# A change to a kernel

A Trainium2 kernel in raw Bass. Each change is traced through the code before it is run; then its result is given, and at the end why.

## The inputs

From the reference program:

~~~python
D_MODEL = 1024
BATCH = 1
SEQ = 512
DEPTH = 2
ATTN_HEADS = 8
HEAD_DIM = 64
ATTN_WIDTH = ATTN_HEADS * HEAD_DIM
DILATED_PATTERNS = ((128, 1), (512, 4), (2048, 16))
REL_BUCKETS = 32
REL_MAX_DISTANCE = 1024
SSD_HEADS = 16
SSD_HEADDIM = 64
SSD_INNER = SSD_HEADS * SSD_HEADDIM
SSD_GROUPS = 2
SSD_STATE = 128
SSD_XBC = SSD_INNER + 2 * SSD_GROUPS * SSD_STATE
SSD_CONV = 7
SSD_CHUNK = 128
SC_WIDTH = 512
SC_CONV = 3
MIX_WIDTH = ATTN_WIDTH + SSD_INNER + SC_WIDTH
N_IN = 3 * ATTN_WIDTH + SSD_INNER + SSD_XBC + 2 * SSD_HEADS + 3 * SC_WIDTH
D_FF = 2816
FFN_CONV = 3
EPS = 1e-6
NEG_INF = -1e30
kernel_name = "hybrid_dilated_ssd_shortconv_encoder"
_drawn_inputs = setup_inputs
def setup_inputs(seed: int = 0) -> dict:
    key = jax.random.key(seed)
    ks = jax.random.split(key, 24)
    nrm = lambda k, shape: jax.random.normal(k, shape, jnp.float32)
    dt0 = jnp.exp(jax.random.uniform(ks[8], (DEPTH, 2, SSD_HEADS), jnp.float32,
                                     math.log(1e-3), math.log(1e-1)))
    return {
        "x": nrm(ks[0], (BATCH, SEQ, D_MODEL)),
        "rel_table": 0.5 * nrm(ks[1], (REL_BUCKETS, ATTN_HEADS)),
        "norm1_g": 1.0 + 0.1 * nrm(ks[2], (DEPTH, D_MODEL)),
        "w_in": nrm(ks[3], (DEPTH, D_MODEL, N_IN)) * D_MODEL ** -0.5,
        "q_norm_g": 1.0 + 0.1 * nrm(ks[4], (DEPTH, HEAD_DIM)),
        "k_norm_g": 1.0 + 0.1 * nrm(ks[5], (DEPTH, HEAD_DIM)),
        "ssd_conv_w": nrm(ks[6], (DEPTH, SSD_CONV, SSD_XBC)) * SSD_CONV ** -0.5,
        "ssd_conv_b": 0.01 * nrm(ks[7], (DEPTH, SSD_XBC)),
        "ssd_dt_bias": dt0 + jnp.log(-jnp.expm1(-dt0)),
        "ssd_a_log": jnp.log(jax.random.uniform(ks[9], (DEPTH, 2, SSD_HEADS), jnp.float32, 1.0, 16.0)),
        "ssd_d": 1.0 + 0.1 * nrm(ks[10], (DEPTH, SSD_HEADS)),
        "ssd_norm_g": 1.0 + 0.1 * nrm(ks[11], (DEPTH, SSD_INNER)),
        "sc_conv_w": nrm(ks[12], (DEPTH, SC_CONV, SC_WIDTH)) * SC_CONV ** -0.5,
        "sc_conv_b": 0.01 * nrm(ks[13], (DEPTH, SC_WIDTH)),
        "w_out": nrm(ks[14], (DEPTH, MIX_WIDTH, D_MODEL)) * MIX_WIDTH ** -0.5,
        "norm2_g": 1.0 + 0.1 * nrm(ks[15], (DEPTH, D_MODEL)),
        "ffn_w_up": nrm(ks[16], (DEPTH, D_MODEL, 2 * D_FF)) * D_MODEL ** -0.5,
        "ffn_conv_w": nrm(ks[17], (DEPTH, FFN_CONV, 2 * D_FF)) * FFN_CONV ** -0.5,
        "ffn_conv_b": 0.01 * nrm(ks[18], (DEPTH, 2 * D_FF)),
        "ffn_w_down": nrm(ks[19], (DEPTH, D_FF, D_MODEL)) * D_FF ** -0.5,
    }
def setup_inputs(seed=0):
    import zlib
    import numpy as np
    out = dict(_drawn_inputs(seed))
    spreads = {}
    factors = {'q_norm_g': 6.744,
     'k_norm_g': 5.996,
     'ssd_conv_b': 3.958,
     'sc_conv_b': 8.0,
     'ffn_conv_b': 6.478}
    for name, (base, spread) in spreads.items():
        noise = np.random.default_rng([zlib.crc32(name.encode()), seed]).standard_normal(out[name].shape)
        drawn = base * np.exp(spread * noise) if base else spread * noise
        out[name] = __import__('jax').numpy.asarray(drawn.astype(out[name].dtype))
    for name, factor in factors.items():
        out[name] = (out[name] * factor).astype(out[name].dtype)
    return out
~~~

## The kernel

This version passes the check below. Parts that the changes do not touch are left out, as marked.

~~~python
import math
from contextlib import ExitStack
import numpy as np
import concourse.bass as bass
from concourse import mybir
F32, F32R = mybir.dt.float32, mybir.dt.float32r
ACT, ALU = mybir.ActivationFunctionType, mybir.AluOpType
P = 128
D_MODEL, SEQ, DEPTH = 1024, 512, 2
HEADS, HEAD_DIM = 8, 64
PATTERNS = ((128, 1), (512, 4), (2048, 16))
BUCKETS, MAX_DISTANCE = 32, 1024
SSD_HEADS, SSD_GROUPS = 16, 2
# ... lines 14 to 18 left out
CHUNK = KT * P
FF_T = D_FF // P
DOWN_C = -(-FF_T // KT)
# ... lines 22 to 39 left out
XBC_ORDER = (8, 9, 10, 11, 0, 1, 2, 3, 4, 5, 6, 7)
CHUNKS = ([("qk", n) for n in range(8)] + [("dt", 0)] + [("v", j) for j in range(4)] + [("xbc", n) for n in XBC_ORDER]
          + [("sc", j) for j in range(12)] + [("z", t) for t in range(8)] + [("o1", m) for m in range(8)]
          + [("o2", m) for m in range(8)] + [("up", j) for j in range(2 * FF_T)] + [("dn", i) for i in range(DOWN_C * KT)])
NCH = len(CHUNKS)
POS = {c: i for i, c in enumerate(CHUNKS)}
SLOTS = CHUNKS[POS["sc", 0]:POS["o2", 0]]
TILES = ([("qk", n) for n in range(8)] + [("dt", 0)] + [("xbc", n) for n in XBC_ORDER] + [("sc", j) for j in range(12)]
         + [("z", t) for t in range(8)] + [("o1", m) for m in range(8)] + [("o2", h) for h in range(16)] + [("up", j) for j in range(2 * FF_T)] + [("down", m) for m in range(KT)])
def _tile_banks():
# ... lines 50 to 56 stand in the diff
        used[last] += 1
    return place, used
TILE_BANK, BANK_USES = _tile_banks()
XBC_BANK7 = sum(TILE_BANK["xbc", n][0] == 7 for n in XBC_ORDER)
UNITS = 4 * HEADS
PAIRS = UNITS // 2
BLOCKS_BEFORE = [11 * (p + 1) // 2 for p in range(PAIRS)]
LAST_PAIR = {n: min(p for p in range(PAIRS) if BLOCKS_BEFORE[p] >= KT * n) for n in range(1, 12)}
def head_of(u):
    return 2 * (u // 8) + u % 2, u % 8 // 2
# ... lines 67 to 72 stand in the diff
        self.handle, self.per, self.now = handle, per, now
    def at(self, k):
        return self.handle, self.now[0] * self.per + k
class Steps:
    def __init__(self, eng, sem):
        self.eng, self.sem, self.n = eng, sem, 0
    def __call__(self, ins):
        ins.then_inc(self.sem, 1)
        self.n += 1
        self.eng.wait_ge(self.sem, self.n)
def build_trunk(nc, a):
    ctx = ExitStack()
    now = [0]
    def sb(name, shape, dt=F32):
        return ctx.enter_context(nc.sbuf_tensor(f"sb_{name}", shape, dt))
    def region(name, kb, *parts):
        found = {}
        for n, at, shape, dt in parts:
            assert at * 1024 + 4 * math.prod(shape[1:]) <= kb * 1024, n
            with ExitStack() as st:
                if at:
                    st.enter_context(nc.sbuf_tensor(f"pad_{n}", [P, int(at * 256)], F32))
# ... lines 95 to 97 left out
    def sem(name, per=0):
        return Count(ctx.enter_context(nc.semaphore(name)), per, now)
# ... lines 100 to 105 left out
    W = sb("w_raw", [P, 2, CHUNK])
    WHI = sb("w_hi", [P, 2, CHUNK], F32R)
    WLO = sb("w_lo", [P, 2, CHUNK], F32R)
# ... lines 109 to 150 left out
    XT, SIN, BT, CS, EA, CB, E = (rm[n] for n in ("x_tok", "s_in", "b_tok", "cs", "exp_cs", "cb", "e"))
    HEAD_E = (E[:, 0, :, :], E[:, 1, :, :], SQ[:, :, :])
    SCC, CX, SCA, SCP, Z = (rm[n] for n in ("sc_c", "sc_cx", "sc_acc", "sc_prod", "z"))
# ... lines 154 to 160 left out
    BANK = ctx.enter_context(nc.psum_tensor("banks", [P, 8, SEQ], F32))
    def bank(i):
        return BANK[:, i, :]
    scratch = nc.dram_tensor("bias_rows", [HEADS, COPIES, REL], F32).ap()
    con_landed, setup_landed = sem("con_landed"), sem("setup_landed")
    gains_landed, par_landed = sem("gains_landed"), sem("par_landed")
    x_landed = [sem(f"x_landed{i}") for i in range(4)]
    x_stored = sem("x_stored")
    sel_done, eps_done = sem("sel_done"), sem("eps_done")
    bias_mm, bias_row = sem("bias_mm"), sem("bias_row")
    bias_stored = sem("bias_stored")
    bias_landed = [sem(f"bias_landed{i}", 32) for i in range(4)]
    w_landed = [sem("w_landed0"), sem("w_landed1")]
    w_hi, w_lo, w_used = sem("w_hi", NCH), sem("w_lo", NCH), sem("w_used", NCH)
    evac = {b: sem(f"evac{b}", BANK_USES[b]) for b in BANK_USES}
    dve_step = sem("dve_step")
    sq_done, sq_added, ss_done = sem("sq_done", 16), sem("sq_added", 14), sem("ss_done", 4)
    ln_done, root_done, square_done = sem("ln_done", 4), sem("root_done", 4), sem("square_done", 1)
    n_hi, n_lo = sem("n_hi", 16), sem("n_lo", 16)
    y_sq, y_tree, y_hi, y_lo = sem("y_sq", 8), sem("y_tree", 4), sem("y_hi", 8), sem("y_lo", 8)
    x_part, x_added, o2_first = sem("x_part", 8), sem("x_added", 8), sem("o2_first", 8)
    qk_sq, qk_ss, qk_ln, qk_root, qk_norm = (sem(n, 8) for n in ("qk_sq_done", "qk_ss", "qk_ln", "qk_root", "qk_norm"))
    qk_high, qk_low = sem("qk_high", 8), sem("qk_low", 8)
    dt_row, r_col = sem("dt_row", 1), sem("r_col", 1)
    xbc_scaled, up_scaled, sca_scaled = sem("xbc_scaled", 12), sem("up_scaled", 2 * FF_T), sem("sca_scaled", 4)
    v_copied = sem("v_copied", 4)
    tap_first, tap_done, silu_done = sem("tap_first", 12), sem("tap_done", 12 * 5), sem("silu_done", 3)
    cx_tap, sca_done, sc_hi, sc_lo = sem("cx_tap", 4), sem("sca_done", 8), sem("sc_hi_done", 4), sem("sc_lo_done", 4)
    at_qk, at_neg, at_exp, at_p = (sem(n, UNITS) for n in ("at_qk", "at_neg", "at_exp", "at_p"))
    at_tr, at_ptc = sem("at_tr", UNITS), sem("at_ptc", UNITS)
    at_pv, at_hi, at_lo = sem("at_pv", UNITS), sem("at_hi", 4), sem("at_lo", 4)
    dt_tr, dt_x, dt_e, dt_w, dt_ln, a_exp, dt_done, lndt_done, da_done = (
        sem(n, 1) for n in ("dt_tr", "dt_x", "dt_e", "dt_w", "dt_ln", "a_exp", "dt_done", "lndt_done", "da_done"))
    cs_mm, cs_row, cs_hi, cs_lo, cs_tr, cs_col, dec_mm, dec_exp, ws_done = (
# ... lines 195 to 202 stand in the diff
    def head_e(h):
        return HEAD_E[h % 8 % 3]
    def par(col, n=1):
        return PAR[:, now[0], col:col + n]
    def column(d, h):
# ... lines 208 to 213 left out
    def _(sp):
# ... lines 215 to 224 left out
        def load(pos, src, row, n=CHUNK):
            g = now[0] * NCH + pos
            if g >= 2:
                sp.wait_ge(w_lo.handle, g - 1)
            sp.dma_start(W[:, g % 2, 0:n], src[row, :, 0:n]).then_inc(w_landed[g % 2].handle, 16)
        for layer in range(DEPTH):
            now[0] = layer
            for pos, (kind, i) in enumerate(CHUNKS):
                if kind == "dt":
                    g = layer * NCH + pos
                    sp.wait_ge(w_lo.handle, g - 1)
                    sp.dma_start(W[:, g % 2, 0:512].rearrange("p (a n) -> p a n", a=2),
                                 a["w_dt"][2 * layer:2 * layer + 2, :, :].rearrange("a p n -> p a n"))\
                        .then_inc(w_landed[g % 2].handle, 16)
                elif kind in ("o1", "o2"):
                    load(pos, a["w_out"], layer * 2 * KT + OUT_ORDER.index((i, int(kind[1]) - 1)))
                elif kind == "up":
                    load(pos, a["w_up"], layer * 2 * FF_T + i)
                elif kind == "dn":
                    last = i % DOWN_C == DOWN_C - 1
                    load(pos, a["w_down"], layer * DOWN_C * KT + i, (FF_T - (DOWN_C - 1) * KT) * P if last else CHUNK)
                else:
                    first = {"qk": C_QK, "v": C_V, "xbc": C_XBC, "z": C_Z, "sc": C_SC}[kind]
                    load(pos, a["w_in"], layer * C_DT + first + i)
                if layer == 0 and (kind, i) == ("qk", 0):
# ... lines 250 to 252 left out
                if layer == 0 and (kind, i) == ("qk", 1):
# ... lines 254 to 257 left out
                if (kind, i) == ("v", 2):
                    if layer == 0:
# ... lines 260 to 263 left out
                for h in range(4, HEADS):
                    if kind == "xbc" and XBC_ORDER.index(i) == 2 + BLOCKS_BEFORE[4 * (h // 2 - 1) - 2] // KT:
# ... lines 266 to 268 left out
        for m in range(KT):
            b, k = TILE_BANK["down", m]
            sp.wait_ge(*evac[b].at(k + 1))
            sp.dma_start(out_rows[:, m, :], X[:, m, :]).then_inc(x_stored.handle, 16)
        sp.wait_ge(x_stored.handle, 16 * KT)
    @block.gpsimd
    def _(pool):
        g = nc.gpsimd
        def w_low(n):
            pool.wait_ge(w_hi.handle, n + 1)
# ... lines 279 to 284 stand in the diff
            pool.wait_ge(*y_sq.at(4 * grp + 4))
            g.tensor_tensor(SQS[:, 0:2, :], SQS[:, 0:2, :], SQS[:, 2:4, :], ALU.add).then_inc(y_tree.handle, 1)
            pool.wait_ge(*y_tree.at(2 * grp + 1))
            g.tensor_tensor(SQS[:, 0, :], SQS[:, 0, :], SQS[:, 1, :], ALU.add).then_inc(y_tree.handle, 1)
        def scale_states(n):
# ... lines 290 to 296 left out
            g.tensor_tensor(SQ[:, j % 2, :].rearrange("p (h e) -> p h e", e=64), XT[:, c, :].rearrange("p (h e) -> p h e", e=64),
                            WS[:, c, col:col + 8].unsqueeze(2).to_broadcast([P, 8, 64]), ALU.mult).then_inc(xs_done.handle, 1)
        def add_directions(h):
            pool.wait_ge(*g_done.at(h + 1))
            g.tensor_tensor(head_e(h)[:, 0, :], head_e(h)[:, 0, :], head_e(h)[:, 1, :], ALU.add).then_inc(gs_done.handle, 1)
        def add_backward(t):
            pool.wait_ge(*y_read.at(t + 1))
            g.tensor_tensor(XC[:, t, 0:SEQ - P], XC[:, t, 0:SEQ - P], T[:, 1, 0:SEQ - P], ALU.add).then_inc(t_read.handle, 1)
        def gate(t):
            pool.wait_ge(*t_read.at(t + 1))
            pool.wait_ge(*z_done.at(t // 4 + 1))
            g.tensor_tensor(XC[:, t, :], XC[:, t, :], Z[:, t % 4, :], ALU.mult).then_inc(y_comb.handle, 1)
        w_low(0)
        w_low(1)
        for layer in range(DEPTH):
            now[0] = layer
            for pos in range(POS["sc", 0]):
                low_after(*CHUNKS[pos])
                if layer == 0 and CHUNKS[pos] == ("qk", 2):
                    pool.wait_ge(bias_row.handle, 2)
# ... lines 317 to 323 stand in the diff
                    g.tensor_tensor(rm["ml_sc"][:, t, :], SCP[:, :], rm["mh_sc"][:, t, :].bitcast(F32), ALU.subtract)\
                        .then_inc(sc_lo.handle, 1)
                for grp in range(SSD_GROUPS):
                    if 0 <= s - GROUP_AT[grp] < 3:
                        for j in range(2):
                            scale_states(6 * grp + 2 * (s - GROUP_AT[grp]) + j)
                if s in ROWS_AT:
                    add_directions(ROWS_AT[s])
# ... lines 332 to 343 left out
            for m in range(KT):
                low_after("o2", m)
            for j in range(2 * FF_T):
                low_after("up", j)
                if j % 2 == 1:
                    t = j // 2
                    pool.wait_ge(*ff_hi.at(t + 1))
                    g.tensor_tensor(FLO[:, t, :], FP[:, :], FHI[:, t, :].bitcast(F32), ALU.subtract).then_inc(ff_lo.handle, 1)
            for i in range(DOWN_C * KT):
                low_after("dn", i)
    @block.scalar
    def _(act):
        sc = nc.scalar
        def w_high(n):
            act.wait_ge(w_landed[n % 2].handle, 16 * (n // 2 + 1))
            sc.activation(WHI[:, n % 2, :], W[:, n % 2, :], ACT.Copy).then_inc(w_hi.handle, 1)
        def high_after(kind, i):
            act.wait_ge(*w_used.at(POS[kind, i] + 1))
            n = now[0] * NCH + POS[kind, i] + 2
            if n < DEPTH * NCH:
# ... lines 364 to 372 left out
        def root(name, src, mean_scale):
# ... lines 374 to 378 left out
            sc.activation(dst, dst, ACT.Exp, scale=-0.5).then_inc(root_done.handle, 1)
        def scan_square(t):
            act.wait_ge(*y_comb.at(t + 1))
            if t >= 4:
                act.wait_ge(*ss_done.at(NORMS.index("ssd0") + 1))
            sc.activation(SQS[:, t % 4, :], XC[:, t, :], ACT.Square).then_inc(y_sq.handle, 1)
        def scan_high(t):
            act.wait_ge(*y_comb.at(t + 1))
            sc.activation(mixed("h", 8 + t), XC[:, t, :], ACT.Copy, scale=par(PA_SNG + t)).then_inc(y_hi.handle, 1)
        def qk_root_of(n):
# ... lines 389 to 392 left out
            sc.activation(QKSQ[:, n, :], QKSQ[:, n, :], ACT.Exp, scale=-0.5).then_inc(qk_root.handle, 1)
# ... lines 394 to 417 left out
        for layer in range(DEPTH):
# ... lines 419 to 432 left out
            for n in range(8):
                b, k = TILE_BANK["qk", n]
                high_after("qk", n)
                act.wait_ge(*evac[b].at(k + 1))
# ... lines 437 to 450 left out
            sc.activation(SM[:, 1, :], SM[:, 1, :], ACT.Exp).then_inc(dt_e.handle, 1)
            sc.activation(par(PA_ALOG, 64), par(PA_ALOG, 64), ACT.Exp).then_inc(a_exp.handle, 1)
# ... lines 453 to 464 left out
            high_after("xbc", XBC_ORDER[0])
            centre_tap(0)
            for p in range(PAIRS):
# ... lines 468 to 476 left out
                for n in range(1, 12):
                    if LAST_PAIR[n] == p:
                        high_after("xbc", XBC_ORDER[n])
                if p and p % 4 == 0:
                    at_out(p // 4 - 1)
            centre_tap(11)
# ... lines 483 to 488 stand in the diff
                    act.wait_ge(*cs_mm.at(1))
                    sc.activation(T[0:64, 0, :], BANK[0:64, 2, :], ACT.Copy).then_inc(cs_row.handle, 1)
                    sc.activation(CS[0:64, :], BANK[0:64, 2, :], ACT.Copy).then_inc(cs_hi.handle, 1)
                    act.wait_ge(*dec_mm.at(1))
                    sc.activation(EW[:, :, :], bank(4).rearrange("p (c n) -> p c n", n=P), ACT.Exp).then_inc(dec_exp.handle, 1)
                    for b in (0, 1, 7):
                        last = max(k for (kd, _), (bk, k) in TILE_BANK.items() if kd == "xbc" and bk == b)
                        act.wait_ge(*evac[b].at(last + 1))
                    for part in (BC[:, :, :], XC[:, 0:4, :], XC[:, 4:8, :]):
                        sc.activation(part, part, ACT.Silu).then_inc(silu_done.handle, 1)
                    sc.preload_act_table_set("natural_log_exp_and_others")
                if s in GROUP_AT:
                    grp = GROUP_AT.index(s)
                    for n in range(5):
# ... lines 503 to 518 stand in the diff
                    act.wait_ge(*evac[b].at(n + 1))
                    if t:
# ... lines 521 to 543 stand in the diff
                    act.wait_ge(*x_added.at(KT - 1))
                    for k in range(4, KT - 1):
                        norm_high(1, k)
                high_after("o2", m)
                if m == 0:
                    root("ssd1", bank(6), 1.0 * SSD_GROUPS / SSD_W)
# ... lines 550 to 558 left out
            for j in range(2 * FF_T):
                t, col = j // 2, PA_FF + 4 * j
                b, _ = TILE_BANK["up", j]
                high_after("up", j)
# ... lines 563 to 569 left out
                if j % 2 == 1:
                    b, n = TILE_BANK["up", j - 1]
                    act.wait_ge(*evac[b].at(n + 1))
                    if t:
                        act.wait_ge(*ff_hi.at(t))
                    sc.activation(FS[:, :], FG[:, t % 2, :], ACT.Silu).then_inc(ff_silu.handle, 1)
            for i in range(DOWN_C * KT):
                high_after("dn", i)
                if i % DOWN_C == DOWN_C - 1 and layer + 1 < DEPTH:
                    b, n = TILE_BANK["down", i // DOWN_C]
                    act.wait_ge(*evac[b].at(n + 1))
                    now[0] = layer + 1
                    norm_high(0, i // DOWN_C)
                    norm_square(0, i // DOWN_C)
                    now[0] = layer
    @block.vector
    def _(dve):
# ... lines 587 to 590 left out
        def setup():
            dve.wait_ge(con_landed.handle, 16)
            v.tensor_tensor(SEL[:, :], con["ident"][:, 0:64], con["ident"][:, 64:128], ALU.add).then_inc(sel_done.handle, 1)
            for r in range(2):
                dve.wait_ge(bias_mm.handle, r + 1)
                v.tensor_tensor(rm["bias_row"][:, 512 * r:512 * r + 512], BANK[0:HEADS, 4 + r, :],
                                rm["log_count"][:, 512 * r:512 * r + 512], ALU.add).then_inc(bias_row.handle, 1)
            dve.wait_ge(par_landed.handle, 16)
        def norm_low(norm, k):
            dve.wait_ge(*n_hi.at(KT * norm + k + 1))
            v.scalar_tensor_tensor(HLO[:, k, :], X[:, k, :], par((PA_N1, PA_N2)[norm] + k), HHI[:, k, :].bitcast(F32),
                                   ALU.mult, ALU.subtract).then_inc(n_lo.handle, 1)
# ... lines 603 to 608 left out
            dve.wait_ge(*sq_done.at(k + 1))
            if k >= 2:
                dve.wait_ge(*sq_added.at(k - 1))
            v.tensor_tensor(SQ[:, 0, :], SQ[:, 0, :] if k >= 2 else QKSQ[:, 0, :], QKSQ[:, k, :], ALU.add).then_inc(sq_added.handle, 1)
        def scan_low(t):
# ... lines 614 to 619 stand in the diff
            b, _ = TILE_BANK["xbc", XBC_ORDER[i]]
            dve.wait_ge(*w_used.at(POS["xbc", XBC_ORDER[i]] + 1))
            v.tensor_tensor(bank(b), bank(b), RSTD, ALU.mult).then_inc(xbc_scaled.handle, 1)
        def tap(i, m):
            n = XBC_ORDER[i]
            b, _ = TILE_BANK["xbc", n]
# ... lines 626 to 633 left out
            ins = v.scalar_tensor_tensor(acc[:, lo:hi], src[:, lo + o:hi + o], par(PA_CONV7 + 8 * n + t), acc[:, lo:hi],
                                         ALU.mult, ALU.add)
            if m == 5:
                ins.then_inc(evac[b].handle, 1)
            else:
                ins.then_inc(tap_done.handle, 1)
        def qk_scale(n):
            src = (Q, K)[n // 4][:, n % 4, :]
            dve.wait_ge(*qk_root.at(n + 1))
            dve.wait_ge(*evac[TILE_BANK["qk", n][0]].at(TILE_BANK["qk", n][1] + 1))
            v.scalar_tensor_tensor(src, src, par((PA_QG, PA_KG)[n // 4]), QKSQ[:, n, :], ALU.mult, ALU.mult)\
                .then_inc(qk_norm.handle, 1)
        def split_low(n):
            dve.wait_ge(*qk_high.at(n + 1))
            v.tensor_tensor((QLO, KLO)[n // 4][:, n % 4, :], (Q, K)[n // 4][:, n % 4, :], (QHI, KHI)[n // 4][:, n % 4, :].bitcast(F32),
                            ALU.subtract).then_inc(qk_low.handle, 1)
        def at_neg_max(u):
# ... lines 651 to 656 left out
            v.tensor_tensor_reduce(S[:, u % 2, :], bank(2 + u % 2), BIAS[:, h % 4, at:at + SEQ], scale=-1.0, scalar=3e38,
                                   op0=ALU.add, op1=ALU.min, accum_out=NEGMAX[:, u % 4:u % 4 + 1]).then_inc(at_neg.handle, 1)
        def at_normalize(u):
            dve.wait_ge(*at_exp.at(u + 1))
            col = slice(u % 4, u % 4 + 1)
            step(v.reciprocal(RDEN[:, col], DEN[:, col]))
            v.tensor_scalar(PR[:, u % 4, :], PR[:, u % 4, :], RDEN[:, col], None, ALU.mult).then_inc(at_p.handle, 1)
        def at_low(t):
            dve.wait_ge(*at_hi.at(t + 1))
            v.tensor_tensor(rm["ml_at"][:, t, :], bank(6), rm["mh_at"][:, t, :].bitcast(F32), ALU.subtract).then_inc(at_lo.handle, 1)
        def chunks(x):
            return x.rearrange("p (c l) -> p c l", l=P)
        def seg(h):
            grp, n = h // 8, h % 8
            dve.wait_ge(*ab_mm.at(h + 1))
            if n >= 3:
                dve.wait_ge(*y_mm.at(8 * grp + 2 * ((n - 3) // 2) + 2))
            elif grp:
                dve.wait_ge(*y_mm.at(8))
            if n % 3 == 2:
                dve.wait_ge(*st_mm.at(6 * grp + 6))
# ... lines 678 to 688 stand in the diff
            dve.wait_ge(*yo_mm.at(t + 1))
            dve.wait_ge(*ea_done.at(2 * t + 2))
            spans = (slice(P, SEQ), slice(0, SEQ - P))
            if t:
                dve.wait_ge(*t_read.at(t))
            for d in range(2):
                step(v.tensor_tensor(T[:, d, spans[d]], BANK[:, 4 + d, spans[d]], EA[:, t % 2, d, :], ALU.mult))
            v.tensor_tensor(XC[:, t, spans[0]], XC[:, t, spans[0]], T[:, 0, spans[0]], ALU.add).then_inc(y_read.handle, 1)
        def mask_products(grp):
            dve.wait_ge(*cb_mm.at(grp + 1))
            for d in range(2):
                v.tensor_tensor(chunks(CB[:, d, :]), chunks(bank(6)), con[("le", "ge")[d]].unsqueeze(1).to_broadcast([P, QT, P]),
                                ALU.mult).then_inc(cb_done.handle, 1)
        def state_in(n):
# ... lines 703 to 712 left out
            step(v.tensor_tensor(T[:, d, :].rearrange("p (h e) -> p h e", e=64), SIN[:, d, i - 1, :].rearrange("p (h e) -> p h e", e=64),
                                 EW[:, c, col:col + 8].unsqueeze(2).to_broadcast([P, 8, 64]), ALU.mult))
            dve.wait_ge(*st_mm.at(n + 1))
            v.tensor_tensor(SIN[:, d, i, :], bank(4 + d), T[:, d, :], ALU.add).then_inc(sin_done.handle, 1)
        for layer in range(DEPTH):
            now[0] = layer
            if layer == 0:
# ... lines 720 to 726 left out
            for n in range(8):
                b, _ = TILE_BANK["qk", n]
                dve.wait_ge(*w_used.at(POS["qk", n] + 1))
                v.tensor_tensor((Q, K)[n // 4][:, n % 4, :], bank(b), RSTD, ALU.mult).then_inc(evac[b].handle, 1)
                if n == 0:
                    v.tensor_tensor(RSTD2, RSTD, RSTD, ALU.mult).then_inc(square_done.handle, 1)
                    v.tensor_copy(T[64:128, 0, :], RS[64:128, 0, :]).then_inc(dt_row.handle, 1)
                if n == 0 and layer == 0:
# ... lines 735 to 740 left out
            dve.wait_ge(*w_used.at(POS["dt", 0] + 1))
            v.tensor_tensor(T[0:64, 0, :], BANK[0:64, b, :], RS[0:64, 0, :], ALU.mult).then_inc(evac[b].handle, 1)
# ... lines 743 to 754 left out
            v.tensor_tensor(SM[:, 1, :], SM[:, 1, :], dtf, ALU.subtract).then_inc(dt_x.handle, 1)
# ... lines 756 to 769 left out
            v.scalar_tensor_tensor(DA[:, :, :], DT[:, :, :], -1.0, par(PA_ALOG, 64).unsqueeze(1).to_broadcast([P, QT, 64]),
                                   ALU.mult, ALU.mult).then_inc(da_done.handle, 1)
# ... lines 772 to 791 left out
            for s, (kind, i) in enumerate(SLOTS):
                if s == 0:
                    at_low(3)
                    dve.wait_ge(*cs_hi.at(1))
                    v.tensor_tensor(CS[64:128, :], BANK[0:64, 2, :], CS[0:64, :].bitcast(F32), ALU.subtract).then_inc(cs_lo.handle, 1)
                    dve.wait_ge(*dec_exp.at(1))
                    v.tensor_tensor(WS[:, :, :], EW[:, :, 0:64], DT[:, :, :], ALU.mult).then_inc(ws_done.handle, 1)
                if s == 1:
                    dve.wait_ge(*cs_tr.at(1))
                    dve.wait_ge(*lndt_done.at(1))
                    step(v.tensor_tensor(AS[:, :, :].rearrange("p c n -> p (c n)"), BANK[:, 3, 0:256], SM[:, 2, :], ALU.subtract))
                    dve.sem_inc(cs_col.handle, 1)
                if s in ROWS_AT:
                    seg(ROWS_AT[s])
# ... lines 806 to 811 left out
                b, n = TILE_BANK[kind, i]
                if kind == "sc" and i % 3 == 0:
                    dve.wait_ge(*w_used.at(POS[kind, i] + 1))
                    if s == 0:
                        dve.wait_ge(*square_done.at(1))
                    v.tensor_tensor(SCC[:, :], bank(b), RSTD2, ALU.mult).then_inc(evac[b].handle, 1)
                if kind == "sc" and i % 3 == 1:
                    b0, n0 = TILE_BANK[kind, i - 1]
                    dve.wait_ge(*w_used.at(POS[kind, i] + 1))
                    dve.wait_ge(*evac[b0].at(n0 + 1))
                    v.tensor_tensor(CX[:, :], bank(b), SCC[:, :], ALU.mult).then_inc(evac[b].handle, 1)
                if kind == "sc" and i % 3 == 2:
                    t = i // 3
                    dve.wait_ge(*w_used.at(POS[kind, i] + 1))
                    if t:
                        dve.wait_ge(*sc_lo.at(t))
                    v.tensor_tensor(bank(b), bank(b), RSTD, ALU.mult).then_inc(sca_scaled.handle, 1)
                    dve.wait_ge(*sca_scaled.at(t + 1))
                    v.tensor_tensor(SCP[:, :], bank(b), SCA[:, :], ALU.mult).then_inc(evac[b].handle, 1)
                    dve.wait_ge(*evac[b].at(n + 1))
                    v.tensor_copy(rm["mh_sc"][:, t, :], SCP[:, :]).then_inc(sc_hi.handle, 1)
                if kind == "o1":
                    dve.wait_ge(*w_used.at(POS[kind, i] + 1))
# ... lines 835 to 840 stand in the diff
                    t = i // 3
                    dve.wait_ge(*cx_tap.at(t + 1))
                    for tp, o in ((0, -1), (2, 1)):
                        lo, hi = max(0, -o), SEQ - max(0, o)
                        v.scalar_tensor_tensor(SCA[:, lo:hi], CX[:, lo + o:hi + o], par(PA_SC + 4 * t + tp), SCA[:, lo:hi],
                                               ALU.mult, ALU.add).then_inc(sca_done.handle, 1)
                        dve.wait_ge(*sca_done.at(2 * t + 1 + tp // 2))
                if kind == "z":
                    dve.wait_ge(*w_used.at(POS[kind, i] + 1))
                    if i < 4:
                        dve.wait_ge(*sc_lo.at(4))
                    else:
                        dve.wait_ge(*y_comb.at(i - 3))
# ... lines 854 to 861 stand in the diff
                dve.wait_ge(*evac[b1].at(n1 + 1))
                for half in range(2):
                    b, n = TILE_BANK["o2", 2 * m + half]
                    root_ready(f"ssd{half}")
                    dve.wait_ge(*(o2_first.at(m + 1) if half == 0 else w_used.at(POS["o2", m] + 1)))
                    if m:
                        dve.wait_ge(*(x_part.at(m) if half == 0 else x_added.at(m)))
                    v.tensor_tensor(T[:, half, :], bank(b), (RSTD2, rm['rstd_ssd1'][:, :])[half], ALU.mult).then_inc(evac[b].handle, 1)
                    dve.wait_ge(*evac[b].at(n + 1))
                    if half:
                        dve.wait_ge(*x_part.at(m + 1))
                    v.tensor_tensor(X[:, m, :], X[:, m, :], T[:, half, :], ALU.add).then_inc((x_part, x_added)[half].handle, 1)
                    if m == KT - 1 and half == 0:
# ... lines 875 to 884 left out
            for j in range(2 * FF_T):
                t, col = j // 2, PA_FF + 4 * j
                b, n = TILE_BANK["up", j]
                acc = (FG, FV)[j % 2][:, t % 2, :]
                dve.wait_ge(*w_used.at(POS["up", j] + 1))
                v.tensor_tensor(bank(b), bank(b), RSTD, ALU.mult).then_inc(up_scaled.handle, 1)
                dve.wait_ge(*ff_tap.at(j + 1))
                step(v.scalar_tensor_tensor(acc[:, 1:SEQ], BANK[:, b, 0:SEQ - 1], par(col), acc[:, 1:SEQ], ALU.mult, ALU.add))
                v.scalar_tensor_tensor(acc[:, 0:SEQ - 1], BANK[:, b, 1:SEQ], par(col + 2), acc[:, 0:SEQ - 1], ALU.mult, ALU.add)\
                    .then_inc(evac[b].handle, 1)
                if j % 2 == 1:
                    dve.wait_ge(*evac[b].at(n + 1))
# ... lines 897 to 899 left out
                    step(v.tensor_tensor(FP[:, :], FS[:, :], acc, ALU.mult))
                    v.tensor_copy(FHI[:, t, :], FP[:, :]).then_inc(ff_hi.handle, 1)
            for m in range(KT):
                b, n = TILE_BANK["down", m]
                dve.wait_ge(*w_used.at(POS["dn", DOWN_C * m + DOWN_C - 1] + 1))
                v.tensor_tensor(X[:, m, :], bank(b), X[:, m, :], ALU.add).then_inc(evac[b].handle, 1)
                if layer + 1 < DEPTH:
                    now[0] = layer + 1
# ... lines 908 to 912 left out
    def _(pe):
# ... lines 914 to 923 left out
        def tile_bank(kind, i):
            b, k = TILE_BANK[kind, i]
            if now[0] or k:
                pe.wait_ge(*evac[b].at(k))
            return b
        def weights(kind, i):
            pe.wait_ge(*w_lo.at(POS[kind, i] + 1))
            return (now[0] * NCH + POS[kind, i]) % 2
        def block_of(kind, i, k, width=P):
# ... lines 933 to 938 left out
        def tile(kind, i, width=P, head=None):
# ... lines 940 to 946 left out
        def scan_sum(grp):
            pe.wait_ge(*y_tree.at(2 * grp + 2))
            if grp == 0:
                pe.wait_ge(*y_read.at(7))
            else:
                pe.wait_ge(*root_done.at(NORMS.index("ssd0") + 1))
# ... lines 953 to 961 left out
        def values(j):
            s = weights("v", j)
            for c in range(QT):
                at = slice(P * c, P * c + P)
                for k in range(2):
                    cols = slice(512 * k, 512 * k + 512)
                    ins = products(bank(2 + c), HHI[:, 2 * j + k, at], HLO[:, 2 * j + k, at], WHI[:, s, cols], WLO[:, s, cols],
                                   j == 0 and k == 0, j == 3 and k == 1)
            ins.then_inc(w_used.handle, 1)
        def qk_pair(p):
            if p:
                pe.wait_ge(*at_neg.at(2 * p))
            for n, (qs, ks) in enumerate(((QHI, KHI), (QLO, KHI), (QHI, KLO))):
                for u in (2 * p, 2 * p + 1):
                    h, qt = head_of(u)
                    hs = slice(64 * (h % 2), 64 * (h % 2) + 64)
# ... lines 978 to 980 left out
        def turn(u):
# ... lines 982 to 984 left out
            for j in range(QT):
                ins = transpose(BANK[:, 4 + u % 2, P * j:P * j + P], PR[:, u % 4, P * j:P * j + P], con["ident"])
            ins.then_inc(at_tr.handle, 1)
        def pv(p):
# ... lines 989 to 992 left out
            for j in range(QT):
                for u in (2 * p, 2 * p + 1):
                    h, half = 2 * t + u % 2, 64 * (u % 2)
                    ins = mm(BANK[half:half + 64, 6, P * qt:P * qt + P], V[:, j, 64 * h:64 * h + 64], PTS[:, u % 4, j, :],
# ... lines 997 to 999 left out
        def cumulate():
            pe.wait_ge(*da_done.at(1))
            pe.wait_ge(*at_neg.at(UNITS))
            for c in range(QT):
                for d in range(2):
                    ins = mm(BANK[DIR * d:DIR * d + DIR, 2, P * c:P * c + P], DA[:, c, DIR * d:DIR * d + DIR],
# ... lines 1006 to 1008 left out
            for c in range(QT):
                for d in range(2):
                    mm(BANK[:, 4, P * c + DIR * d:P * c + DIR * d + DIR], con[("gt", "lt")[d]],
                       DA[:, c, DIR * d:DIR * d + DIR], start=True, stop=True)
                ins = mm(BANK[:, 4, P * c + 64:P * c + P], con["ones"], DA[:, c, :], start=True, stop=True)
            ins.then_inc(dec_mm.handle, 1)
        def to_tokens(grp):
            pe.wait_ge(*silu_done.at(2 + grp))
# ... lines 1017 to 1023 stand in the diff
                pe.wait_ge(*dec_exp.at(1))
                pe.wait_ge(*at_lo.at(4))
                pe.wait_ge(*evac[7].at(XBC_BANK7))
            for c in range(QT):
                ins = transpose(BANK[:, 2, P * c:P * c + P], BC[:, grp, P * c:P * c + P], con["ident"])
            ins.then_inc(tok_tr.handle, 1)
            for c in range(QT):
                for m in range(4):
                    ins = transpose(BANK[:, 4 + c, P * m:P * m + P], XC[:, 4 * grp + m, P * c:P * c + P], con["ident"])
                ins.then_inc(tok_tr.handle, 1)
        def chunk_products(grp):
            pe.wait_ge(*tok_copied.at(5 * grp + 5))
            for c in range(QT):
                at = slice(P * c, P * c + P)
                ins = mm(BANK[:, 6, at], BC[:, grp, at], BC[:, 2 + grp, at], start=True, stop=True)
# ... lines 1039 to 1041 left out
            d, c = direction_chunk(j)
            pe.wait_ge(*xs_done.at(n + 1))
            if j >= 2:
                pe.wait_ge(*sin_done.at(n - 1))
            mm(bank(4 + d), BT[:, c, :], SQ[:, j % 2, :], start=True, stop=True).then_inc(st_mm.handle, 1)
# ... lines 1047 to 1053 stand in the diff
            if h % 8 == 0:
                pe.wait_ge(*tok_copied.at(5 * (h // 8) + 1))
            if h == 0:
                pe.wait_ge(sel_done.handle, 1)
            for d in range(2):
                ins = mm(bank(2 + d), SEL[:, column(d, h):column(d, h) + 1].to_broadcast([P, P]), CS[:, :], start=True, stop=True)
            ins.then_inc(ab_mm.handle, 1)
        def within(t):
            pe.wait_ge(*gs_done.at(2 * t + 2))
            if t % 4 == 0:
                pe.wait_ge(*cb_done.at(2 * (t // 4) + 2))
            if t >= 2:
                pe.wait_ge(*y_read.at(t - 1))
            for c in range(QT):
                for h in (2 * t, 2 * t + 1):
                    half = 64 * (h % 2)
                    ins = mm(BANK[half:half + 64, 6 + t % 2, P * c:P * c + P], XT[:, c, 64 * (h % 8):64 * (h % 8) + 64],
                             head_e(h)[:, 0, P * c:P * c + P], start=True, stop=True)
                    if c == QT - 1:
                        ins.then_inc(y_mm.handle, 1)
        def from_states(t):
            grp, at = t // 4, slice(P * (t % 4), P * (t % 4) + P)
            pe.wait_ge(*sin_done.at(6 * grp + 6))
            if t:
                pe.wait_ge(*y_read.at(t))
            for i in range(QT - 1):
                for d in range(2):
                    c = i + 1 if d == 0 else QT - 2 - i
                    ins = mm(BANK[:, 4 + d, P * c:P * c + P], SIN[:, d, i, at], BC[:, 2 + grp, P * c:P * c + P],
                             start=True, stop=True)
            ins.then_inc(yo_mm.handle, 1)
        def output_first(m, head):
            s, b = weights("o1", m), tile_bank("o1", m)
            for k in range(KT):
                if k == KT // 2 and head is not None:
                    row_sums(head)
                at = slice(P * k, P * k + P)
                ins = products(bank(b), WHI[:, s, at], WLO[:, s, at], mixed("h", k), mixed("l", k), k == 0, k == KT - 1)
            ins.then_inc(w_used.handle, 1)
        def output_scan(m):
            s = weights("o2", m)
            for grp in range(SSD_GROUPS):
                b = tile_bank("o2", 2 * m + grp)
                for k in range(4):
                    if m == 0:
                        pe.wait_ge(*y_lo.at(4 * grp + k + 1))
                    at = slice(P * (4 * grp + k), P * (4 * grp + k) + P)
                    ins = products(bank(b), WHI[:, s, at], WLO[:, s, at], mixed("h", 8 + 4 * grp + k), mixed("l", 8 + 4 * grp + k),
                                   k == 0, k == 3)
                ins.then_inc((o2_first, w_used)[grp].handle, 1)
        for layer in range(DEPTH):
            now[0] = layer
            for n in range(8):
                for k in range(KT):
# ... lines 1108 to 1114 stand in the diff
                if n == 1 and layer == 0:
                    bias_rows()
                if n >= 1:
                    qk_sum(n - 1)
            tile("dt", 0, 64)
            qk_sum(7)
            values(0)
            b, n = TILE_BANK["dt", 0]
            pe.wait_ge(*evac[b].at(n + 1))
            pe.wait_ge(*dt_row.at(1))
            pe.wait_ge(*qk_ln.at(7))
            for c in range(QT):
                ins = transpose(BANK[:, 6, P * c:P * c + P], T[:, 0, P * c:P * c + P], con["ident"])
# ... lines 1128 to 1131 left out
            for k in range(KT):
                block_of("xbc", XBC_ORDER[0], k)
# ... lines 1134 to 1140 left out
            for p in range(PAIRS):
                if p + 1 < PAIRS:
                    qk_pair(p + 1)
                for upto in (BLOCKS_BEFORE[p] - 2, BLOCKS_BEFORE[p]):
                    while done < upto:
                        block_of("xbc", XBC_ORDER[1 + done // KT], done % KT)
# ... lines 1147 to 1151 left out
            for s, (kind, i) in enumerate(SLOTS):
                if kind == "o1":
                    output_first(i, ROWS_AT.get(s))
                else:
                    tile(kind, i, head=ROWS_AT.get(s))
# ... lines 1157 to 1159 left out
                if s == 1:
                    pe.wait_ge(*cs_row.at(1))
                    for c in range(QT):
                        ins = transpose(BANK[:, 3, 64 * c:64 * c + 64], T[0:64, 0, P * c:P * c + P], con["ident"][0:64, 0:64])
# ... lines 1164 to 1177 left out
            pe.wait_ge(*y_read.at(8))
# ... lines 1179 to 1227 left out
def kernel(x, rel_table, norm1_g, w_in, q_norm_g, k_norm_g, ssd_conv_w, ssd_conv_b, ssd_dt_bias, ssd_a_log, ssd_d,
# ... lines 1229 to 1236 left out
    sc = np.stack([_blocks(m, KT) for m in (wc, wxin, wb)], axis=2).reshape(DEPTH, 12, P, CHUNK)
# ... lines 1238 to 1243 left out
    up = np.stack(np.split(_blocks(f(ffn_w_up), KT), 2, axis=1), axis=2)
# ... lines 1245 to 1278 left out
~~~

## The check

Each version is built for the chip and then run in the instruction-level simulator with its race detector on. The run must end, and the outputs must be finite and agree with the reference within bounds. A version can fail by a data race, a semaphore race, a deadlock, NaN or inf, wrong values, a read of memory that it has not written, or a refusal by the build. The simulator fills memory that was never written with NaN and refuses most reads of bytes that still belong to an earlier tile.

## Change 1, to the kernel above

~~~diff
--- before.py
+++ after.py
@@ -50,7 +50,7 @@
     place, used, last = {}, {0: 0, 1: 0, 7: 0}, 1
     for kind, i in TILES:
         if kind in ("xbc", "o2", "up"):
-            last = (1, 7, 0)[(XBC_ORDER.index(i) if kind == "xbc" else i) % 3]
+            last = (1, 7, 0)[{"xbc": XBC_ORDER.index(i) if kind == "xbc" else 0, "o2": i, "up": i + 1}[kind] % 3]
         else:
             last = 1 - last % 7
         place[kind, i] = last, used[last]
@@ -67,6 +67,7 @@
 GROUP_AT = (2, 14)
 ROWS_AT = {GROUP_AT[h // 8] + 3 + h % 8: h for h in range(SSD_HEADS)}
 PAIR_AT = {GROUP_AT[t // 4] + 5 + 2 * (t % 4): t for t in range(SSD_HEADS // 2)}
+EXP_MAX = 3e38
 NORMS = ("norm1", "ssd0", "ssd1", "norm2")
 class Count:
     def __init__(self, handle, per, now):
@@ -195,8 +196,8 @@
         sem(n, 1) for n in ("cs_mm", "cs_row", "cs_hi_done", "cs_lo_done", "cs_tr", "cs_col", "dec_mm", "dec_exp", "ws_done"))
     tok_tr, tok_copied = sem("tok_tr", 10), sem("tok_copied", 10)
     cb_mm, cb_done, xs_done, st_mm, sin_done = sem("cb_mm", 2), sem("cb_done", 4), sem("xs_done", 12), sem("st_mm", 12), sem("sin_done", 12)
-    ab_mm, seg_read, seg_done, e_done, ea_done, g_done, gs_done, y_mm = (
-        sem(n, SSD_HEADS) for n in ("ab_mm", "seg_read", "seg_done", "e_done", "ea_done", "g_done", "gs_done", "y_mm"))
+    ab_mm, seg_read, e_done, ea_done, g_done, gs_done, y_mm = (
+        sem(n, SSD_HEADS) for n in ("ab_mm", "seg_read", "e_done", "ea_done", "g_done", "gs_done", "y_mm"))
     yo_mm, y_read, t_read, z_copied, y_comb = (sem(n, 8) for n in ("yo_mm", "y_read", "t_read", "z_copied", "y_comb"))
     z_done = sem("z_done", 2)
     ff_tap, ff_silu, ff_hi, ff_lo = sem("ff_tap", 2 * FF_T), sem("ff_silu_done", FF_T), sem("ff_hi_done", FF_T), sem("ff_lo_done", FF_T)
@@ -279,6 +280,8 @@
             g.tensor_tensor(WLO[:, n % 2, :], W[:, n % 2, :], WHI[:, n % 2, :].bitcast(F32), ALU.subtract).then_inc(w_lo.handle, 1)
         def low_after(kind, i):
             n = now[0] * NCH + POS[kind, i] + 2
+            if (kind, i) == ("o2", 0):
+                pool.wait_ge(w_lo.handle, n)
             if n < DEPTH * NCH:
                 w_low(n)
         def sum_squares(grp):
@@ -317,7 +320,6 @@
                     g.dma_start(scratch[:, :, :], rm["bias_row"][:, :].unsqueeze(1).to_broadcast([HEADS, COPIES, REL]))\
                         .then_inc(bias_stored.handle, 16)
             for s, (kind, i) in enumerate(SLOTS):
-                low_after(kind, i)
                 if kind == "sc" and i % 3 == 2:
                     t = i // 3
                     pool.wait_ge(*sc_hi.at(t + 1))
@@ -483,6 +485,21 @@
             at_evac(UNITS - 2)
             at_evac(UNITS - 1)
             for s, (kind, i) in enumerate(SLOTS):
+                if s in ROWS_AT:
+                    h = ROWS_AT[s]
+                    half = slice(64 * (h % 2), 64 * (h % 2) + 64)
+                    act.wait_ge(*seg_read.at(h + 1))
+                    sc.activation(head_e(h), head_e(h), ACT.Exp).then_inc(e_done.handle, 1)
+                    if h >= 4:
+                        act.wait_ge(*y_read.at(h // 2 - 1))
+                    sc.activation(EA[half, (h // 2) % 2, :, :].rearrange("p d l -> p (d l)"),
+                                  BANK[half, 2:4, :].rearrange("p b s -> p (b s)")[:, P:P + 768], ACT.Exp).then_inc(ea_done.handle, 1)
+                if s and SLOTS[s - 1] in (("z", 3), ("z", 7)):
+                    for last in (SLOTS[s - 1][1] - 1, SLOTS[s - 1][1]):
+                        b, n = TILE_BANK["z", last]
+                        act.wait_ge(*evac[b].at(n + 1))
+                    sc.activation(Z[:, :, :], Z[:, :, :], ACT.Silu).then_inc(z_done.handle, 1)
+                    sc.preload_act_table_set("natural_log_exp_and_others")
                 high_after(kind, i)
                 if s == 0:
                     at_out(3)
@@ -503,16 +520,6 @@
                         act.wait_ge(*tok_tr.at(5 * grp + n + 1))
                         dst = BT[:, :, :].rearrange("p c n -> p (c n)") if n == 0 else XT[:, n - 1, :]
                         sc.activation(dst, bank((2, 4, 5, 6, 7)[n]), ACT.Copy).then_inc(tok_copied.handle, 1)
-                if s in ROWS_AT:
-                    h = ROWS_AT[s]
-                    half = slice(64 * (h % 2), 64 * (h % 2) + 64)
-                    act.wait_ge(*seg_read.at(h + 1))
-                    if h >= 4:
-                        act.wait_ge(*y_read.at(h // 2 - 1))
-                    sc.activation(EA[half, (h // 2) % 2, :, :].rearrange("p d l -> p (d l)"),
-                                  BANK[half, 2:4, :].rearrange("p b s -> p (b s)")[:, P:P + 768], ACT.Exp).then_inc(ea_done.handle, 1)
-                    act.wait_ge(*seg_done.at(h + 1))
-                    sc.activation(head_e(h), head_e(h), ACT.Exp).then_inc(e_done.handle, 1)
                 if kind == "sc" and i % 3 == 1:
                     t = i // 3
                     b, n = TILE_BANK[kind, i]
@@ -521,23 +528,19 @@
                         act.wait_ge(*sc_hi.at(t))
                     sc.activation(SCA[:, :], CX[:, :], ACT.Identity, bias=par(PA_SC + 4 * t + 3), scale=par(PA_SC + 4 * t + 1))\
                         .then_inc(cx_tap.handle, 1)
-                if kind == "z" and i % 4 == 3:
-                    for last in (i - 1, i):
-                        b, n = TILE_BANK[kind, last]
-                        act.wait_ge(*evac[b].at(n + 1))
-                    sc.activation(Z[:, :, :], Z[:, :, :], ACT.Silu).then_inc(z_done.handle, 1)
-                    sc.preload_act_table_set("natural_log_exp_and_others")
                 if 20 <= s < 24:
                     scan_square(s - 20)
                     scan_high(s - 20)
+                if s == 25:
+                    act.wait_ge(*y_read.at(8))
+                    for t in range(4, 7):
+                        scan_high(t)
                 if s == 26:
+                    scan_high(7)
                     root("ssd0", bank(6), 1.0 * SSD_GROUPS / SSD_W)
                     for t in range(4, 7):
                         scan_square(t)
             scan_square(7)
-            act.wait_ge(*y_read.at(8))
-            for t in range(4, 8):
-                scan_high(t)
             for m in range(KT):
                 if m == KT - 1:
                     act.wait_ge(*o2_first.at(KT))
@@ -614,6 +617,11 @@
             dve.wait_ge(*y_hi.at(t + 1))
             v.scalar_tensor_tensor(mixed("l", 8 + t), XC[:, t, :], par(PA_SNG + t), mixed("h", 8 + t).bitcast(F32),
                                    ALU.mult, ALU.subtract).then_inc(y_lo.handle, 1)
+        def low_after(kind, i):
+            n = now[0] * NCH + POS[kind, i] + 2
+            dve.wait_ge(w_hi.handle, n + 1)
+            dve.wait_ge(w_lo.handle, n)
+            v.tensor_tensor(WLO[:, n % 2, :], W[:, n % 2, :], WHI[:, n % 2, :].bitcast(F32), ALU.subtract).then_inc(w_lo.handle, 1)
         def root_ready(name):
             dve.wait_ge(*root_done.at(NORMS.index(name) + 1))
         def xbc_scale(i):
@@ -678,11 +686,9 @@
             columns = AS[:, :, h:h + DIR + 1:DIR].rearrange("p c d -> p d c").unsqueeze(3).to_broadcast([P, 2, QT, P])
             v.tensor_tensor(head_e(h).rearrange("p d (c l) -> p d c l", l=P),
                             BANK[:, 2:4, :].rearrange("p d (c l) -> p d c l", l=P), columns, ALU.subtract).then_inc(seg_read.handle, 1)
-            dve.wait_ge(*seg_read.at(h + 1))
-            v.tensor_scalar(head_e(h), head_e(h), 80.0, None, ALU.min).then_inc(seg_done.handle, 1)
         def weigh(h):
             dve.wait_ge(*e_done.at(h + 1))
-            v.tensor_tensor(head_e(h), head_e(h), CB[:, :, :], ALU.mult).then_inc(g_done.handle, 1)
+            v.scalar_tensor_tensor(head_e(h), head_e(h), EXP_MAX, CB[:, :, :], ALU.min, ALU.mult).then_inc(g_done.handle, 1)
         def combine(t):
             dve.wait_ge(*y_mm.at(2 * t + 2))
             step(v.scalar_tensor_tensor(XC[:, t, :], XC[:, t, :], par(PA_D + t), bank(6 + t % 2), ALU.mult, ALU.add))
@@ -835,6 +841,7 @@
                     v.tensor_tensor(X[:, i, :], bank(b), X[:, i, :], ALU.add).then_inc(evac[b].handle, 1)
                 if s in ROWS_AT:
                     weigh(ROWS_AT[s])
+                low_after(kind, i)
                 if s in PAIR_AT:
                     combine(PAIR_AT[s])
                 if kind == "sc" and i % 3 == 1:
@@ -854,8 +861,9 @@
                     v.tensor_tensor(Z[:, i % 4, :], bank(b), RSTD, ALU.mult).then_inc(evac[b].handle, 1)
                 if 20 <= s < 24:
                     scan_low(s - 20)
-            for t in range(4, 8):
-                scan_low(t)
+                if s == 25:
+                    for t in range(4, 8):
+                        scan_low(t)
             dve.wait_ge(*t_read.at(8))
             for m in range(KT):
                 b1, n1 = TILE_BANK["o1", m]
@@ -1017,7 +1025,7 @@
             if grp:
                 pe.wait_ge(*y_read.at(4))
                 pe.wait_ge(*ea_done.at(8))
-                pe.wait_ge(*seg_done.at(8))
+                pe.wait_ge(*seg_read.at(8))
             else:
                 pe.wait_ge(*cs_lo.at(1))
                 pe.wait_ge(*cs_row.at(1))
@@ -1047,7 +1055,7 @@
         def row_sums(h):
             if h:
                 pe.wait_ge(*ea_done.at(h))
-                pe.wait_ge(*seg_done.at(h))
+                pe.wait_ge(*seg_read.at(h))
             else:
                 pe.wait_ge(*cs_lo.at(1))
                 pe.wait_ge(*cs_col.at(1))
@@ -1108,7 +1116,7 @@
                     if n == 0:
                         pe.wait_ge(*n_lo.at(k + 1))
                     block_of("qk", n, k)
-                    if (n, k) == (1, 1):
+                    if (n, k) == (1, 1 if layer else 3):
                         if layer == 0:
                             pe.wait_ge(con_landed.handle, 16)
                         norm_sum(0)
~~~

### Trace

1. The hunks in order.
   - `_tile_banks`: `up` tiles rotate with `i + 1`.
   - `EXP_MAX = 3e38` is new.
   - The semaphore `seg_done` is dropped.
   - Pool: `low_after` waits on `w_lo` at `("o2", 0)`, and its call in the SLOTS loop is gone.
   - ACT: the row block (E, EA) and the Z Silu move ahead of `high_after`, and Exp of E now precedes EA.
   - ACT: `scan_high(4..7)` moves to s = 25 and 26.
   - DVE: a new `low_after` writes WLO in each slot.
   - DVE: the clamp at 80 is removed, and `weigh` does min with EXP_MAX, then mult.
   - DVE: `scan_low(4..7)` moves to s = 25.
   - PE: `seg_done` waits become `seg_read`, and layer 0 calls `norm_sum(0)` at (1, 3).

2. Banks. FF_T = 22, so `up` has 44 tiles. The last three `o2` tiles, h = 13, 14, 15, use 7, 0, 1. Now up 0, 1, 2 use 7, 0, 1, and up 43 has 44 % 3 = 2, bank 0. `down` 0 takes `1 - 0 % 7` = 1; previously up 43 was in bank 7 and gave `1 - 7 % 7` = 1 too. Is any count stale? `BANK_USES` and each `k` come from the same table, and `tile_bank` waits `evac[b].at(k)`. Up 0 therefore waits for the DVE's reading of o2 tile 13. Counts agree.

3. Handover of `w_lo`. Pool's last call before the slots is at POS(sc,0) - 1, giving n = sc0 + 1 and a count of sc0 + 2. DVE at sc0 has n = sc0 + 2 and waits `w_lo.handle, n`, exactly that count. A middle slot waits for DVE's own previous increment. DVE's last slot is (o1, 7), n = o2_0 + 1, leaving o2_0 + 2. Pool at (o2, 0) waits for n = o2_0 + 2. Every n carries `now[0] * NCH`, so layer 1 repeats it. Could two engines' increments meet one wait in either order? Both handovers are ordered by a wait, so no.

4. WLO reuse. DVE writes WLO[n % 2] after `w_hi` ≥ n + 1. ACT reaches that `w_high(n)` only after `w_used` of chunk n - 2, a matmul completion. PE's readers are finished, and SP reloads W only after `w_lo`. Operands are SBUF F32 with a bitcast WHI and an F32R output, which the Vector engine may handle.

5. Does ACT's early row block close a cycle? Take s = 5, h = 0. ACT waits `seg_read` 1; DVE's `seg(0)` is early in slot 5 and waits `ab_mm`; PE issues it midway through tile 5. That tile needs `w_lo` from DVE slot 3 and `w_hi` from ACT slot 3. DVE then waits `w_used`, weighs after `e_done`, and only afterwards waits for `w_hi`. ACT issued Exp before `high_after`, so it moves.
   Middle, h = 8 at s = 17: `y_read.at(3)` comes from `combine(2)` at s = 11. Last, h = 15 at s = 24: `y_read.at(6)` comes from `combine(5)` at s = 21. All are earlier slots.

6. Z. (z,3) is s = 15; Silu is now at the head of ACT slot 16 and waits for evacuations from DVE slots 14 and 15. DVE at (z,4), s = 16, waits `y_comb.at(1)` after `low_after`. That low part needs `w_hi` from ACT slot 16, issued after Silu, and Silu depends on nothing in DVE slot 16. `gate(0)` gets `z_done` 1. For (z,7), s = 19, Silu is at s = 20. Pool's exact position for `gate` is left out, but its inputs come no later than the slots needing it. No cycle follows from the printed lines.

7. s = 25. DVE runs `low_after`, then `combine(7)` (14 + 5 + 6 = 25), then `scan_low(4..7)`, which needs `y_hi` 8. ACT issues `scan_high(7)` only in slot 26, after `high_after` there. Does that need a blocked DVE? Its `w_used` needs PE tile 26: weights from DVE slot 24 and the bank of o1 tile 4, also evacuated in slot 24. The W load for chunk s + 2 needs `w_lo` count g - 1, covering the slot-26 chunk from DVE slot 24. `y_comb` 8 comes from Pool after `y_read` 8, which DVE issued before the scan. It completes. PE tile 27 uses the low part made in slot 25.

8. Could the earlier writes to `mixed("h", 12..15)` hit live bytes? `act.wait_ge(*y_read.at(8))` precedes them, which means `combine(7)` has run, so PE's `within` and `from_states` are done with XT, E and SIN. What vanished is the implicit `y_comb` 8 before `scan_high(4)`, which covered Z against `gate(7)`. The region layout is left out, so overlap with Z cannot be decided. XC[:, t] is read only after `y_comb.at(t + 1)`.

9. Banks 2 and 3 in the rows. `seg` is the only DVE reader, and ACT's EA reads after `seg_read`. PE rewrites after `ea_done(h)` and `seg_read(h)`. The removed clamp touched only SBUF, so replacing `seg_done` loses no PSUM cover. E's Exp follows the only write of `seg`. Reuse of a head buffer still waits `y_mm`, after weigh and the Pool addition.

10. Values without the clamp. In the masked half, `cs` differences are positive. With decay rates up to 16 and softplus steps about 0.1 to 0.2, 128 tokens can reach 200 to 300, above fp32's exponent limit near 88, so E can hold inf. Does inf propagate? `weigh` computes min(inf, 3e38) = 3e38 first, then multiplies by a masked CB of exactly 0 (times the `le`/`ge` mask), giving 0. Valid entries are at most about dt and untouched. Min and mult in one `scalar_tensor_tensor` over SBUF [P, 2, 512] is legal. EA exponentiates the unsubtracted, negative rows. No NaN forms, and outputs stay finite. An intermediate inf in E does exist; whether the check objects to a transient one is not settled by the code.

11. `norm_sum(0)` at (1, 3) in layer 0. Tile qk 1 uses bank 1 for the first time, waiting for no evacuation, so a two-block delay holds nobody. DVE's first evacuation needs RSTD, which still arrives from PE ahead of any wait on `evac`.

12. Forecast. Counts, handovers and slot order close. The riskiest access is Exp's overflow in E; `ALU.min` with EXP_MAX before the multiply closes its effect on results, leaving only possible objection to a transient inf. Second is the undecidable overlap of step 8. A pass is the likelier outcome.

Verdict before the run: it passes the check (chance of passing: 70 in 100).

### Result

The version produced NaN or inf.

~~~text
NonfiniteError: dt.float32@sb_e_set:[[2048, 128], [1, 1024]]_acted has 158 nonfinite elements, 0.12054443359375%
~~~

## Trying a fix

Step 10 found the overflow and left open whether a transient inf is refused. It is: 158 nonfinite elements of the 128 by 1024 `acted` output in `sb_e_set`, a head's in-place Exp. `weigh` clips too late; the difference must be bounded before Exp, so the clamp returns to `seg`.

~~~diff
--- before.py
+++ after.py
@@ -685,6 +685,7 @@
                 dve.wait_ge(*st_mm.at(6 * grp + 6))
             columns = AS[:, :, h:h + DIR + 1:DIR].rearrange("p c d -> p d c").unsqueeze(3).to_broadcast([P, 2, QT, P])
-            v.tensor_tensor(head_e(h).rearrange("p d (c l) -> p d c l", l=P),
-                            BANK[:, 2:4, :].rearrange("p d (c l) -> p d c l", l=P), columns, ALU.subtract).then_inc(seg_read.handle, 1)
+            step(v.tensor_tensor(head_e(h).rearrange("p d (c l) -> p d c l", l=P),
+                                 BANK[:, 2:4, :].rearrange("p d (c l) -> p d c l", l=P), columns, ALU.subtract))
+            v.tensor_scalar(head_e(h), head_e(h), 80.0, None, ALU.min).then_inc(seg_read.handle, 1)
         def weigh(h):
             dve.wait_ge(*e_done.at(h + 1))
~~~

Exp now sees at most 80, about 5.5e34, which is finite. `step` orders the subtraction before the clamp, and the clamp's single `seg_read` increment keeps every count and covers both the PSUM read and the E write for ACT and PE. No wait is added that depends on another engine. What remains is a fault hidden behind the first, chiefly the undecided overlap of `mixed` with Z in step 8. A pass is likelier. Chance of passing: 80 in 100.

The patched version passed the check.

The pass confirms that bounding the argument before Exp removes the nonfinite values; the patched version was not run on a chip. It cures the fault and gives up the change's removal of the clamp. The `EXP_MAX` minimum stays in `weigh`, now redundant.

## Why change 1 failed

The deciding rule is that an inf in an activation's `acted` output fails, even on the way to a finite result. It comes from the message; the check's list says "NaN or inf". Before the change the clamp at 80 and `act.wait_ge(*seg_done.at(h + 1))` kept Exp finite.

By the code a chip would likely give sound numbers: the later minimum turns inf into 3e38, and CB is exactly 0 there if the `le` and `ge` masks, whose contents are left out, hold 0 at those elements. Not run on a chip.

The trace in hindsight. Step 10 reached the overflow and then let it go: "whether the check objects to a transient one is not settled by the code". The check lists "NaN or inf" as a failure of its own, beside "wrong values", while it asks for finite outputs as well. Step 12 is right that the later min closes the effect on results, but it gave the possible objection too little weight in forecasting a pass.

Step 9 holds that `seg_read` suffices for banks 2 and 3. The patched version does not test that on its own, because its `seg_read` is incremented by the clamp and so comes after the subtraction. Step 8 left a possible overlap with Z open; the patched version keeps the `scan_high` placement and passes with the race detector on.

To carry over. When a clamp moves from before an exponential to after it, compute the largest unclamped argument, masked elements included, and compare it with about 88.7 for fp32. A later min or a zero mask does not help if the check inspects the exponential's own result.
